# Splitting the lowering of the streamed `up_b` weight blocks between GpSimd subtraction and an accumulating DMA

A Trainium2 kernel in raw Bass, reviewed for correctness before it was run.

## The reference

~~~python
import math
import jax, jax.numpy as jnp
from jax import lax
import numpy as np
D_MODEL = 1024
BATCH = 1
SEQ = 512
DEPTH = 1
CHUNK = 64
HEAD_DIM = 64
N_HEADS_FOX = 8
N_HEADS_CHUNK = 8
WIDTH_FOX = N_HEADS_FOX * HEAD_DIM
WIDTH_CHUNK = N_HEADS_CHUNK * HEAD_DIM
LEFT_CHUNKS = 8
BAND_CHUNKS = LEFT_CHUNKS + 1
REL_CLIP = 128
Q_BLOCK = 128
D_FF = 2816
CONV_WIDTH = 3
LN_EPS = 1e-5
N_MOD = 6
PROJ_SIZES = (WIDTH_FOX, WIDTH_FOX, WIDTH_FOX, N_HEADS_FOX,
              WIDTH_CHUNK, WIDTH_CHUNK, WIDTH_CHUNK, D_MODEL, D_MODEL)
PROJ_COLS = sum(PROJ_SIZES)
def _layer_norm(x, gain=None, bias=None):
    xf = x.astype(jnp.float32)
    mu = jnp.mean(xf, axis=-1, keepdims=True)
    var = jnp.mean(jnp.square(xf - mu), axis=-1, keepdims=True)
    y = (xf - mu) * lax.rsqrt(var + LN_EPS)
    if gain is not None:
        y = y * gain.astype(jnp.float32) + bias.astype(jnp.float32)
    return y.astype(x.dtype)
def _forgetting_attention(q, k, v, f_logit):
    b, s, h, dh = q.shape
    n_blk = s // Q_BLOCK
    log_f = jax.nn.log_sigmoid(f_logit.astype(jnp.float32))
    cum = jnp.cumsum(log_f, axis=1).transpose(0, 2, 1)
    scale = 1.0 / math.sqrt(dh)
    k_pos = jnp.arange(s)
    q_blocks = q.reshape(b, n_blk, Q_BLOCK, h, dh).transpose(1, 0, 2, 3, 4)
    cum_blocks = cum.reshape(b, h, n_blk, Q_BLOCK).transpose(2, 0, 1, 3)
    neg = jnp.finfo(jnp.float32).min
    def block(args):
        qb, cq, i = args
        q_pos = i * Q_BLOCK + jnp.arange(Q_BLOCK)
        logits = jnp.einsum('bqhd,bkhd->bhqk', qb, k).astype(jnp.float32) * scale
        logits = logits + cq[:, :, :, None] - cum[:, :, None, :]
        mask = k_pos[None, :] <= q_pos[:, None]
        logits = jnp.where(mask[None, None], logits, neg)
        p = jax.nn.softmax(logits, axis=-1).astype(v.dtype)
        return jnp.einsum('bhqk,bkhd->bqhd', p, v)
    out = lax.map(block, (q_blocks, cum_blocks, jnp.arange(n_blk)))
    return out.transpose(1, 0, 2, 3, 4).reshape(b, s, h * dh)
def _chunk_band_attention(q, k, v, rel_table):
    b, s, h, dh = q.shape
    n_c = s // CHUNK
    band = BAND_CHUNKS * CHUNK
    qc = q.reshape(b, n_c, CHUNK, h, dh)
    pad = ((0, 0), (LEFT_CHUNKS, 0), (0, 0), (0, 0), (0, 0))
    kp = jnp.pad(k.reshape(b, n_c, CHUNK, h, dh), pad)
    vp = jnp.pad(v.reshape(b, n_c, CHUNK, h, dh), pad)
    band_idx = jnp.arange(n_c)[:, None] + jnp.arange(BAND_CHUNKS)[None, :]
    kb = kp[:, band_idx].reshape(b, n_c, band, h, dh)
    vb = vp[:, band_idx].reshape(b, n_c, band, h, dh)
    valid = jnp.repeat(band_idx >= LEFT_CHUNKS, CHUNK, axis=1)
    q_off = LEFT_CHUNKS * CHUNK + np.arange(CHUNK)
    rel = np.clip(q_off[:, None] - np.arange(band)[None, :], -REL_CLIP, REL_CLIP) + REL_CLIP
    bias = rel_table[:, rel].astype(jnp.float32)
    scale = 1.0 / math.sqrt(dh)
    logits = jnp.einsum('bcqhd,bckhd->bchqk', qc, kb).astype(jnp.float32) * scale
    logits = logits + bias[None, None]
    logits = jnp.where(valid[None, :, None, None, :], logits, jnp.finfo(jnp.float32).min)
    p = jax.nn.softmax(logits, axis=-1).astype(v.dtype)
    out = jnp.einsum('bchqk,bckhd->bcqhd', p, vb)
    return out.reshape(b, s, h * dh)
def _causal_depthwise_conv(u, w, bias):
    s = u.shape[1]
    up = jnp.pad(u, ((0, 0), (CONV_WIDTH - 1, 0), (0, 0)))
    y = bias
    for j in range(CONV_WIDTH):
        y = y + w[j] * up[:, j:j + s]
    return y
def first_inputs(seed: int = 0) -> dict:
    key = jax.random.key(seed)
    ks = jax.random.split(key, 20)
    beta = (8.0 * DEPTH) ** -0.25
    f32 = jnp.float32
    nrm = lambda k, shape: jax.random.normal(k, shape, f32)
    col_scale = np.concatenate([
        np.ones(2 * WIDTH_FOX), beta * np.ones(WIDTH_FOX), 0.5 * np.ones(N_HEADS_FOX),
        np.ones(2 * WIDTH_CHUNK), beta * np.ones(WIDTH_CHUNK), np.ones(2 * D_MODEL)]).astype(np.float32)
    w_in = nrm(ks[2], (DEPTH, D_MODEL, PROJ_COLS)) * (D_MODEL ** -0.5) * jnp.asarray(col_scale)
    b_f = jnp.linspace(1.0, 5.0, N_HEADS_FOX, dtype=f32)[None, :] + 0.1 * nrm(ks[3], (DEPTH, N_HEADS_FOX))
    rel_bias = 0.5 * nrm(ks[4], (DEPTH, N_HEADS_CHUNK, 2 * REL_CLIP + 1))
    w_br_fox = nrm(ks[5], (DEPTH, WIDTH_FOX, D_MODEL)) * WIDTH_FOX ** -0.5
    w_br_chunk = nrm(ks[6], (DEPTH, WIDTH_CHUNK, D_MODEL)) * WIDTH_CHUNK ** -0.5
    w_out = nrm(ks[7], (DEPTH, D_MODEL, D_MODEL)) * (D_MODEL ** -0.5) * beta
    w_up = nrm(ks[8], (DEPTH, D_MODEL, 2 * D_FF)) * D_MODEL ** -0.5
    conv_w = 0.3 * nrm(ks[9], (DEPTH, CONV_WIDTH, 2 * D_FF)) + jnp.array([0.0, 0.0, 1.0], f32)[None, :, None]
    conv_b = 0.01 * nrm(ks[10], (DEPTH, 2 * D_FF))
    w_down = nrm(ks[11], (DEPTH, D_FF, D_MODEL)) * (D_FF ** -0.5) * beta
    w_ada = 0.2 * nrm(ks[12], (DEPTH, D_MODEL, N_MOD * D_MODEL)) * D_MODEL ** -0.5
    b_ada = 0.01 * nrm(ks[13], (DEPTH, N_MOD * D_MODEL))
    ln1_g = 1.0 + 0.05 * nrm(ks[14], (DEPTH, D_MODEL))
    ln1_b = 0.01 * nrm(ks[15], (DEPTH, D_MODEL))
    ln2_g = 1.0 + 0.05 * nrm(ks[16], (DEPTH, D_MODEL))
    ln2_b = 0.01 * nrm(ks[17], (DEPTH, D_MODEL))
    x = nrm(ks[0], (BATCH, SEQ, D_MODEL))
    c = nrm(ks[1], (BATCH, D_MODEL))
    return {"x": x, "c": c, "w_in": w_in, "b_f": b_f, "rel_bias": rel_bias,
            "w_br_fox": w_br_fox, "w_br_chunk": w_br_chunk, "w_out": w_out,
            "w_up": w_up, "conv_w": conv_w, "conv_b": conv_b, "w_down": w_down,
            "w_ada": w_ada, "b_ada": b_ada, "ln1_g": ln1_g, "ln1_b": ln1_b,
            "ln2_g": ln2_g, "ln2_b": ln2_b}
def first_block(x, c, w_in, b_f, rel_bias, w_br_fox, w_br_chunk, w_out, w_up, conv_w,
              conv_b, w_down, w_ada, b_ada, ln1_g, ln1_b, ln2_g, ln2_b):
    alpha = (2.0 * DEPTH) ** 0.25
    b, s, _ = x.shape
    split_points = list(np.cumsum(PROJ_SIZES)[:-1])
    cond = jax.nn.silu(c)
    for l in range(DEPTH):
        mod = cond @ w_ada[l] + b_ada[l]
        sh1, sc1, g1, sh2, sc2, g2 = jnp.split(mod[:, None, :], N_MOD, axis=-1)
        h = _layer_norm(x) * (1.0 + sc1) + sh1
        proj = h @ w_in[l]
        q_a, k_a, v_a, f_a, q_c, k_c, v_c, gate_a, gate_c = jnp.split(proj, split_points, axis=-1)
        heads_a = lambda t: t.reshape(b, s, N_HEADS_FOX, HEAD_DIM)
        heads_c = lambda t: t.reshape(b, s, N_HEADS_CHUNK, HEAD_DIM)
        o_a = _forgetting_attention(heads_a(q_a), heads_a(k_a), heads_a(v_a), f_a + b_f[l])
        o_c = _chunk_band_attention(heads_c(q_c), heads_c(k_c), heads_c(v_c), rel_bias[l])
        merged = (jax.nn.sigmoid(gate_a) * (o_a @ w_br_fox[l])
                  + jax.nn.sigmoid(gate_c) * (o_c @ w_br_chunk[l]))
        mix = merged @ w_out[l]
        x = _layer_norm(alpha * x + (1.0 + g1) * mix, ln1_g[l], ln1_b[l])
        h = _layer_norm(x) * (1.0 + sc2) + sh2
        u = _causal_depthwise_conv(h @ w_up[l], conv_w[l], conv_b[l])
        a, val = jnp.split(u, 2, axis=-1)
        y = (jax.nn.silu(a) * val) @ w_down[l]
        x = _layer_norm(alpha * x + (1.0 + g2) * y, ln2_g[l], ln2_b[l])
    return x
DEPTH_2 = 2
N_MIXERS = 2
N_META = 16
N_HEADS = 16
QK_NOPE_DIM = 64
QK_ROPE_DIM = 32
QK_HEAD_DIM = QK_NOPE_DIM + QK_ROPE_DIM
V_HEAD_DIM = 64
Q_LORA_RANK = 384
KV_LORA_RANK = 256
ROPE_THETA = 10000.0
POOL_WINDOWS = (2, 4, 8, 16)
N_POOL_GROUPS = len(POOL_WINDOWS)
POOL_GROUP_DIM = D_MODEL // N_POOL_GROUPS
NORM_EPS = 1e-6
N_MLA_LAYERS = len(range(0, DEPTH_2, N_MIXERS))
N_POOL_LAYERS = DEPTH_2 - N_MLA_LAYERS
def rmsnorm(x, g):
    xf = x.astype(jnp.float32)
    y = xf * lax.rsqrt(jnp.mean(xf * xf, axis=-1, keepdims=True) + NORM_EPS)
    return (y * g.astype(jnp.float32)).astype(x.dtype)
def rope_tables(length):
    inv = 1.0 / (ROPE_THETA ** (jnp.arange(0, QK_ROPE_DIM, 2, dtype=jnp.float32) / QK_ROPE_DIM))
    ang = jnp.arange(length, dtype=jnp.float32)[:, None] * inv[None, :]
    return jnp.cos(ang), jnp.sin(ang)
def apply_rope(x, cos, sin):
    xf = x.astype(jnp.float32)
    x1, x2 = jnp.split(xf, 2, axis=-1)
    c = cos[None, :, None, :]
    s = sin[None, :, None, :]
    return jnp.concatenate([x1 * c - x2 * s, x2 * c + x1 * s], axis=-1).astype(x.dtype)
def mla_mixer(h, w_dqkv, q_norm, w_uq, kv_norm, w_ukv, w_o, cos, sin):
    B, L, _ = h.shape
    a = h @ w_dqkv
    c_q, c_kv, k_rope = jnp.split(a, [Q_LORA_RANK, Q_LORA_RANK + KV_LORA_RANK], axis=-1)
    c_q = rmsnorm(c_q, q_norm)
    c_kv = rmsnorm(c_kv, kv_norm)
    q = (c_q @ w_uq).reshape(B, L, N_HEADS, QK_HEAD_DIM)
    q = jnp.concatenate([q[..., :QK_NOPE_DIM], apply_rope(q[..., QK_NOPE_DIM:], cos, sin)], axis=-1)
    kv = (c_kv @ w_ukv).reshape(B, L, N_HEADS, QK_NOPE_DIM + V_HEAD_DIM)
    k_nope, v = jnp.split(kv, [QK_NOPE_DIM], axis=-1)
    k_rope = apply_rope(k_rope[:, :, None, :], cos, sin)
    k = jnp.concatenate([k_nope, jnp.broadcast_to(k_rope, (B, L, N_HEADS, QK_ROPE_DIM))], axis=-1)
    scale = QK_HEAD_DIM ** -0.5
    outs = []
    for start in range(0, L, Q_BLOCK):
        end = start + Q_BLOCK
        qb = q[:, start:end]
        kb = k[:, :end]
        vb = v[:, :end]
        s = jnp.einsum('bqhd,bkhd->bhqk', qb, kb).astype(jnp.float32) * scale
        mask = jnp.arange(start, end)[:, None] >= jnp.arange(end)[None, :]
        s = jnp.where(mask[None, None], s, -jnp.inf)
        p = jax.nn.softmax(s, axis=-1).astype(vb.dtype)
        outs.append(jnp.einsum('bhqk,bkhd->bqhd', p, vb))
    o = jnp.concatenate(outs, axis=1).reshape(B, L, N_HEADS * V_HEAD_DIM)
    return o @ w_o
def pool_mixer(h, w_group, scale):
    B, L, D = h.shape
    hf = h.astype(jnp.float32).reshape(B, L, N_POOL_GROUPS, POOL_GROUP_DIM)
    csum = jnp.cumsum(hf, axis=1)
    t = jnp.arange(1, L + 1, dtype=jnp.float32)
    means = []
    for g, w in enumerate(POOL_WINDOWS):
        cg = csum[:, :, g, :]
        prev = jnp.pad(cg[:, :L - w], ((0, 0), (w, 0), (0, 0)))
        cnt = jnp.minimum(t, float(w))[None, :, None]
        means.append((cg - prev) / cnt)
    pooled = jnp.stack(means, axis=2)
    mixed = (pooled - hf).astype(h.dtype)
    y = jnp.einsum('blgc,gcd->blgd', mixed, w_group).reshape(B, L, D)
    return y * scale
def conv_ffn(h, w_up, conv_w, conv_b, w_down):
    L = h.shape[1]
    u = h @ w_up
    up = jnp.pad(u, ((0, 0), (CONV_WIDTH - 1, 0), (0, 0)))
    u = conv_b + sum(conv_w[j] * up[:, j:j + L] for j in range(CONV_WIDTH))
    gate, val = jnp.split(u, 2, axis=-1)
    return (jax.nn.silu(gate) * val) @ w_down
def second_inputs(seed: int = 0) -> dict:
    key = jax.random.key(seed)
    ks = jax.random.split(key, 24)
    f32 = jnp.float32
    def nrm(k, shape, fan_in):
        return jax.random.normal(k, shape, f32) * (fan_in ** -0.5)
    def gain(k, shape, s=0.05):
        return 1.0 + s * jax.random.normal(k, shape, f32)
    return {
        "x": jax.random.normal(ks[0], (BATCH, SEQ, D_MODEL), f32),
        "meta_tokens": jax.random.normal(ks[1], (N_META, D_MODEL), f32),
        "norm_mix_pre": gain(ks[2], (DEPTH_2, D_MODEL)),
        "norm_mix_post": gain(ks[3], (DEPTH_2, D_MODEL)),
        "norm_ffn_pre": gain(ks[4], (DEPTH_2, D_MODEL)),
        "norm_ffn_post": gain(ks[5], (DEPTH_2, D_MODEL)),
        "mla_w_dqkv": nrm(ks[6], (N_MLA_LAYERS, D_MODEL, Q_LORA_RANK + KV_LORA_RANK + QK_ROPE_DIM), D_MODEL),
        "mla_q_norm": gain(ks[7], (N_MLA_LAYERS, Q_LORA_RANK)),
        "mla_w_uq": nrm(ks[8], (N_MLA_LAYERS, Q_LORA_RANK, N_HEADS * QK_HEAD_DIM), Q_LORA_RANK),
        "mla_kv_norm": gain(ks[9], (N_MLA_LAYERS, KV_LORA_RANK)),
        "mla_w_ukv": nrm(ks[10], (N_MLA_LAYERS, KV_LORA_RANK, N_HEADS * (QK_NOPE_DIM + V_HEAD_DIM)), KV_LORA_RANK),
        "mla_w_o": nrm(ks[11], (N_MLA_LAYERS, N_HEADS * V_HEAD_DIM, D_MODEL), N_HEADS * V_HEAD_DIM),
        "pool_w_group": nrm(ks[12], (N_POOL_LAYERS, N_POOL_GROUPS, POOL_GROUP_DIM, POOL_GROUP_DIM), POOL_GROUP_DIM),
        "pool_scale": gain(ks[13], (N_POOL_LAYERS, D_MODEL), 0.1),
        "ffn_w_up": nrm(ks[14], (DEPTH_2, D_MODEL, 2 * D_FF), D_MODEL),
        "ffn_conv_w": nrm(ks[15], (DEPTH_2, CONV_WIDTH, 2 * D_FF), CONV_WIDTH),
        "ffn_conv_b": 0.01 * jax.random.normal(ks[16], (DEPTH_2, 2 * D_FF), f32),
        "ffn_w_down": nrm(ks[17], (DEPTH_2, D_FF, D_MODEL), D_FF),
    }
def second_block(x, meta_tokens, norm_mix_pre, norm_mix_post, norm_ffn_pre, norm_ffn_post,
              mla_w_dqkv, mla_q_norm, mla_w_uq, mla_kv_norm, mla_w_ukv, mla_w_o,
              pool_w_group, pool_scale, ffn_w_up, ffn_conv_w, ffn_conv_b, ffn_w_down):
    B, S, D = x.shape
    L = N_META + S
    L_pad = -(-L // Q_BLOCK) * Q_BLOCK
    meta = jnp.broadcast_to(meta_tokens.astype(x.dtype)[None], (B, N_META, D))
    h = jnp.concatenate([meta, x, jnp.zeros((B, L_pad - L, D), x.dtype)], axis=1)
    cos, sin = rope_tables(L_pad)
    for i in range(DEPTH_2):
        j = i // N_MIXERS
        a = rmsnorm(h, norm_mix_pre[i])
        if i % N_MIXERS == 0:
            m = mla_mixer(a, mla_w_dqkv[j], mla_q_norm[j], mla_w_uq[j], mla_kv_norm[j],
                          mla_w_ukv[j], mla_w_o[j], cos, sin)
        else:
            m = pool_mixer(a, pool_w_group[j], pool_scale[j])
        h = h + rmsnorm(m, norm_mix_post[i])
        f = conv_ffn(rmsnorm(h, norm_ffn_pre[i]), ffn_w_up[i], ffn_conv_w[i], ffn_conv_b[i], ffn_w_down[i])
        h = h + rmsnorm(f, norm_ffn_post[i])
    return h[:, N_META:L]
def setup_inputs(seed=0):
    out = dict(first_inputs(seed))
    for name, value in second_inputs(seed + 1).items():
        if name != "x":
            out[name + "_2"] = value
    return out
def reference(
    x, c, w_in, b_f, rel_bias, w_br_fox, w_br_chunk, w_out, w_up, conv_w, conv_b, w_down, w_ada,
    b_ada, ln1_g, ln1_b, ln2_g, ln2_b, meta_tokens_2, norm_mix_pre_2, norm_mix_post_2,
    norm_ffn_pre_2, norm_ffn_post_2, mla_w_dqkv_2, mla_q_norm_2, mla_w_uq_2, mla_kv_norm_2,
    mla_w_ukv_2, mla_w_o_2, pool_w_group_2, pool_scale_2, ffn_w_up_2, ffn_conv_w_2,
    ffn_conv_b_2, ffn_w_down_2,
):
    x = first_block(
        x, c, w_in, b_f, rel_bias, w_br_fox, w_br_chunk, w_out, w_up, conv_w, conv_b, w_down,
        w_ada, b_ada, ln1_g, ln1_b, ln2_g, ln2_b,
    )
    return second_block(
        x, meta_tokens_2, norm_mix_pre_2, norm_mix_post_2, norm_ffn_pre_2, norm_ffn_post_2,
        mla_w_dqkv_2, mla_q_norm_2, mla_w_uq_2, mla_kv_norm_2, mla_w_ukv_2, mla_w_o_2,
        pool_w_group_2, pool_scale_2, ffn_w_up_2, ffn_conv_w_2, ffn_conv_b_2, ffn_w_down_2,
    )
_drawn_inputs = setup_inputs
def setup_inputs(seed=0):
    import zlib
    import numpy as np
    out = dict(_drawn_inputs(seed))
    spreads = {}
    factors = {'rel_bias': 2.98, 'conv_b': 5.038, 'b_ada': 2.886, 'ffn_conv_b_2': 5.217}
    for name, (base, spread) in spreads.items():
        noise = np.random.default_rng([zlib.crc32(name.encode()), seed]).standard_normal(out[name].shape)
        drawn = base * np.exp(spread * noise) if base else spread * noise
        out[name] = __import__('jax').numpy.asarray(drawn.astype(out[name].dtype))
    for name, factor in factors.items():
        out[name] = (out[name] * factor).astype(out[name].dtype)
    return out
~~~

## The kernel before

This version passed the check below.

Parts that the change does not touch are left out, as marked.

~~~python
from contextlib import ExitStack
import concourse.bass as bass
from concourse import mybir
P = 128
D = 1024
KD = D // P
S1 = 512
META = 16
S2 = S1 + META
H1 = 8
H2 = 16
FF = 2816
KF = FF // P
QB = 128
RQ, RKV = 384, 256
NOPE, ROPE = 64, 32
POOLS = (2, 4, 8, 16)
ALPHA = 2.0 ** 0.25
LN_EPS, RMS_EPS = 1e-5, 1e-6
BLK = 1024
C_PAD = P - META
SHIFT = 16
RING = 4
# ... lines 24 to 26 left out
ALU = mybir.AluOpType
ACT = mybir.ActivationFunctionType
AX = mybir.AxisListType
ds = bass.ds
STAGES = [
# ... lines 32 to 36 left out
DOWN_ROWS = (1,) * (24 - KF) + (2,) * (KF - 12)
# ... lines 38 to 41 left out
NBLK = _n
NSTREAM = NBLK + RING
BATCH = {
# ... lines 45 to 52 left out
NB = {name: b for name, b, _ in STAGES}
FULL0, FREE0, _f, _u = {}, {}, 0, [0, 0, 0, 0]
TAILS = {"wo": (1, 4), "down_b": (1, 4), "pool": (0, 8), "down_c": (1, 4)}
# ... lines 56 to 59 left out
TAIL_N = {name: j for j, name in enumerate(TAILS)}
# ... lines 61 to 68 left out
FREE_END = list(_u)
# ... lines 70 to 76 left out
ATT = {"mla": (TILES2, KEYS2, S2, H2 // 2, 256)}
ORDER2 = ((0, 1, 2, 3, 4), (0, 1, 2, 4, 3))
V_PAIR = 3 * 64
V_TILE = H2 // 2 * V_PAIR
# ... lines 81 to 84 left out
V_HEAD = 64 + 1
HALF2 = 272
COL2 = 512 - HALF2
HALVES = ((0, HALF2), (HALF2, S2))
FIRST = {"up_c": META - 2, "down_c": META}
POOL_TILES = (((0, META), (META, P), (META + P, P)), ((HALF2, P), (HALF2 + P, P)))
BAND = P + 16
# ... lines 92 to 99 left out
NVEC = _v
SET_UP = 14
ADA_ORDER = (1, 0, 2, 3, 4, 5)
ADA_PE = (5, 6, 7)
ADA_DVE = KD - len(ADA_PE)
def program(nc, xT, meta, stream, ada, vecs, consts, rel, rope, yT):
    with ExitStack() as ctx:
        def sb(name, cols, dt=F32):
            return ctx.enter_context(nc.sbuf_tensor(name, [P, cols], dt))
        def region(*tensors):
            with ExitStack() as over:
                return [over.enter_context(nc.sbuf_tensor(n, [P, c], dt)) for n, c, dt in tensors]
        def sem(name):
            return ctx.enter_context(nc.semaphore(name))
        X = sb("X", KD * S2)
        w_raw = sb("w_raw", RING * BLK)
        w_hi = sb("w_hi", RING * BLK, F32R)
        w_lo = sb("w_lo", RING * BLK, F32R)
        work = sb("work", 4 * S2)
        RS = sb("RS", S2)
# ... lines 120 to 131 left out
        lnw = sb("lnw", 2 * 8 * KD + WIDE1)
        lnc = sb("lnc", 2 * 8 + 2 + 2 * KD)
        st = sb("st", 2 * 32)
        (m_out,) = region(("m_out", KD * S2, F32))
        V2, kr = region(("V2", 5 * V_TILE, F32), ("kr", S2, F32))
        (_, sqx) = region(("over_H_hi", KD * S2, F32), ("sqx", KD * S2, F32))
        H_hi = sb("H_hi", KD * S2, F32R)
        H_lo = sb("H_lo", KD * S2, F32R)
        (_, QK, XC, ada_w, ada_acc) = region(
            ("shift", SHIFT, F32), ("QK", 16 * S1, F32), ("XC", KD * S2, F32), ("ada_w", KD * D, F32),
            ("ada_acc", D, F32))
        (_, _, V_all, rel_raw, rel_hi, rel_lo, q_hi, q_lo, k_hi, k_lo, PT1, ON1, _, sel_bf, F_bf, F_tmp) = region(
            ("shift_", SHIFT, F32), ("over_QK", 16 * S1, F32), ("V_all", NQ1 * H1 * 2 * V_HEAD + 63, F32), ("rel_raw", 2 * 256, F32), ("rel_hi", 2 * 2 * 256, F32R), ("rel_lo", 2 * 2 * 256, F32R),
            ("q_hi", S1, F32R), ("q_lo", S1, F32R), ("k_hi", 2 * S1, F32R), ("k_lo", 2 * S1, F32R),
            ("PT1", 2 * 2 * S1, F32), ("ON1", 8 * P, F32), ("free_", 897, F32), ("sel_bf", 8 * P, BF16), ("F_bf", S1, BF16),
            ("F_tmp", S1, BF16))
        (O_split, mg_hi, mg_lo, gate, acc) = region(
            ("O_split", SHIFT + 16 * S1, F32R), ("mg_hi", KD * S1, F32R), ("mg_lo", KD * S1, F32R),
            ("gate", 4 * S1, F32), ("acc", 4 * S1, F32))
        mid_hi, mid_lo = region(("mid_hi", KF * S2, F32R), ("mid_lo", KF * S2, F32R))
        (Q2, K2, c_hi, c_lo, cos_t, sin_t) = region(
            ("Q2", H2 * S2, F32), ("K2", KD * S2, F32), ("c_hi", 5 * S2 + C_PAD, F32R),
            ("c_lo", 5 * S2 + C_PAD, F32R), ("cos_t", S2, F32), ("sin_t", S2, F32))
        (_, _, PT2, O2, _, q2_hi, q2_lo, k2_hi, k2_lo) = region(
            ("over_Q2", H2 * S2, F32), ("over_K2", KD * S2, F32), ("PT2", 2 * 4 * S2, F32), ("O2", S2, F32),
            ("over_c", 2560 - S2, F32), ("q2_hi", 2 * S2, F32R), ("q2_lo", 2 * S2, F32R),
            ("k2_hi", 2 * S2, F32R), ("k2_lo", 2 * S2, F32R))
        (OQ_lo, OK_hi) = region(("OQ_lo", H2 * S2 - SHIFT, F32R), ("OK_hi", SHIFT + KD * S2, F32R))
        (_, up_w_hi, up_w_lo) = region(("over_wo", (H2 + KD) * S2, F32), ("up_w_hi", RING * BLK, F32R),
                                       ("up_w_lo", RING * BLK, F32R))
        (_, up1_w_hi, up1_w_lo) = region(("shift1", SHIFT, F32), ("up1_w_hi", RING * BLK, F32R),
                                         ("up1_w_lo", RING * BLK, F32R))
        own_room = {"up_a": (up1_w_hi, up1_w_lo), "up_b": (up_w_hi, up_w_lo)}
        z_all, band_w = region(("z_all", 5 * D, F32), ("band_w", 4 * P, F32))
        (_, bands) = region(("over_mid", 2 * KF * S2, F32), ("bands", 3 * BAND, F32))
        PS = ctx.enter_context(nc.psum_tensor("PS", [P, 4, 2 * 512], F32))
        w_in = [sem(f"w_in{i}") for i in range(RING)]
        w_hi_ok, w_lo_ok = sem("w_hi_ok"), sem("w_lo_ok")
        w_used = sem("w_used")
        full = sem("full")
        free = [sem(f"free{i}") for i in range(4)]
        x_in = [sem(f"x_in{k}") for k in range(KD)]
        meta_in, vec_in = sem("meta_in"), sem("vec_in")
        cst_in, set_up, tab_in = sem("cst_in"), sem("set_up"), sem("tab_in")
        dve, act = sem("dve_step"), sem("act_step")
        ada_in = [sem(f"ada_in{i}") for i in range(KD)]
        def ada_slot(c):
            return 2 if isinstance(c, int) and c == 1 else 0
        def ada_sum(c):
            return QK[:, 0:D] if isinstance(c, int) and c == 1 else ada_acc[:, :]
        ada_used, ada_pe, ada_mm, cond_ok = sem("ada_used"), sem("ada_pe"), sem("ada_mm"), sem("cond_ok")
        shift_ok = sem("shift_ok")
        n_mean, n_xc, n_sq, n_sq_used, n_ln, n_r0, n_rs = (
            sem(s) for s in ("n_mean", "n_xc", "n_sq", "n_sq_used", "n_ln", "n_r0", "n_rs"))
        sq4_ok, sum4_ok = sem("sq4_ok"), sem("sum4_ok")
        xa_ok = sem("xa_ok")
        lnw_ok, meta_ok = sem("lnw_ok"), sem("meta_ok")
        t_ok, t_hi, h_ok = sem("t_ok"), sem("t_hi"), sem("h_ok")
        f_z, f_ln, f_ok = sem("f_z"), sem("f_ln"), sem("f_ok")
        q_ok = sem("q_ok")
        kr_ok, rope_hi, rope_lo = sem("kr_ok"), sem("rope_hi"), sem("rope_lo")
        kh_ok, kl_ok, qh_ok, ql_ok = sem("kh_ok"), sem("kl_ok"), sem("qh_ok"), sem("ql_ok")
        rel_in, rel_ok, rh_ok, rl_ok = sem("rel_in"), sem("rel_ok"), sem("rh_ok"), sem("rl_ok")
        s1_full, nmax1_ok, p1_ok = sem("s1_full"), sem("nmax1_ok"), sem("p1_ok")
        pt1_full, pt1_act, pt1_dve, pv1_done = sem("pt1_full"), sem("pt1_act"), sem("pt1_dve"), sem("pv1_done")
        inv1_ok, on1_ok, ot1_full = sem("inv1_ok"), sem("on1_ok"), sem("ot1_full")
        o1_hi, o1_lo = sem("o1_hi"), sem("o1_lo")
        stg_hi, stg_lo = sem("stg_hi"), sem("stg_lo")
        s_full, nmax_ok = sem("s_full"), sem("nmax_ok")
        p_ok = sem("p_ok")
        pt_full, pt_ok = sem("pt_full"), sem("pt_ok")
        pv_done = sem("pv_done")
        ln_ok, inv_ok, o_ok, fin_ok = sem("ln_ok"), sem("inv_ok"), sem("o_ok"), sem("fin_ok")
        pt0_ok, two_ok = sem("pt0_ok"), sem("two_ok")
        pieces_ok = sem("pieces_ok")
        o_hi, o_lo = sem("o_hi"), sem("o_lo")
        a_ok, mh_ok, ml_ok = sem("a_ok"), sem("mh_ok"), sem("ml_ok")
        y_ok, s_ok, mid_ok, midh_ok, midl_ok = (sem(s) for s in ("y_ok", "s_ok", "mid_ok", "midh_ok", "midl_ok"))
        out_done = sem("out_done")
# ... lines 211 to 296 left out
        def z_done(eng, i):
            if i == 4:
                eng.wait_ge(w_used, BLK0["pool"] + 2 + RING)
            else:
                eng.wait_ge(zt_ok, (3, 1, 2, 4)[i])
# ... lines 302 to 336 left out
        def wait_half(eng, name, s, i):
# ... lines 338 to 342 left out
            elif m < 3:
                eng.wait_ge(tail_ok[1], {"wo": 0, "down_b": 3, "down_c": 14}[name] + m + 1)
            else:
                eng.wait_ge(w_used, BLK0[name] + 2 * NB[name] + RING)
# ... lines 347 to 354 left out
        class Chain:
# ... lines 356 to 360 left out
            def wait(self, back=0):
                n = self.base + self.k - back
                self.eng.wait_ge(self.s, n if self.g is None else self.g * self.per + n)
            def turn(self, g, per):
                self.base, self.k, self.g, self.per = self.base + self.k, 0, g, per
            def end(self, turns):
                assert self.k == self.per, (self.k, self.per)
                self.base, self.k, self.g = self.base + turns * self.per, 0, None
# ... lines 369 to 413 left out
        TURNED = (slice(64, P), slice(0, 64))
        PLAIN = (slice(0, 64), slice(64, P))
# ... lines 416 to 455 left out
        def _(sp):
            for k in range(KD):
                sp.dma_start(X[:, k * S2 + META:(k + 1) * S2], xT[k]).then_inc(x_in[k], 16)
            def load_w(n, slot, at=None):
                if at is None:
                    at = n if n > BLK0["forget"] else (n + 1) % (BLK0["forget"] + 1)
                sp.wait_ge(w_lo_ok, n + 1)
                sp.dma_start(w_raw[:, slot * BLK:(slot + 1) * BLK],
                             stream[ds(at, 1)].rearrange("a p c -> p (a c)")).then_inc(w_in[slot], 16)
# ... lines 465 to 518 left out
        def _(pe):
# ... lines 520 to 533 left out
            def batch(name, bi, g, n, blocks, tiles, kks, cols, x, T, h_ready=None, between=None, place=None):
                done = 0
                for bi_, b in enumerate(blocks):
                    slot = (BLK0[name] + b) % RING
                    kk = kks[bi_] if isinstance(kks, tuple) else kks
                    pe.wait_ge(w_lo_ok, n + (b + 1 + RING))
                    for m in range(tiles):
                        if bi_ == 0:
# ... lines 542 to 736 left out
            def ada_turn(c):
# ... lines 738 to 745 left out
                else:
                    pe.wait_ge(ada_used, c * KD + (2 * ADA_DVE - KD))
                ada_rows(c, ada_sum(c), ones[:, :], not first, True).then_inc(ada_mm, 1)
            ada_turn(0)
            ada_turn(1)
# ... lines 751 to 760 left out
            with pe.Fori(0, 2) as g:
                for b in range(4):
                    slot = (BLK0["v"] + b) % RING
                    pe.wait_ge(w_lo_ok, g * 4 + (BLK0["v"] + b + 1 + RING))
                    for t in range(4):
                        if b == 0:
# ... lines 767 to 798 left out
            def w_ready(n):
                pe.wait_ge(w_lo_ok, n + 1 + RING)
            def half_block(name, b, s, rows, k0, x, start, stop, begin_tile=None, told=0, teller=None, h_wait=None,
                           cuts=None, aside=None):
# ... lines 803 to 806 left out
                for m in range(4):
                    if begin_tile is not None:
                        begin_tile(m)
                    for k in range(rows):
                        if m == 0 and h_wait is not None:
                            h_wait(k0 + k)
                        xh, xl = x(k0 + k)
# ... lines 814 to 1001 left out
            def pool_norm(s, k):
                pe.wait_ge(sqx_ok[s], TAIL_N["down_b"] * KD + k + 1)
                for i, (t0, _) in enumerate(POOL_TILES[s]):
                    o = 512 * s + i * P
# ... lines 1006 to 1009 left out
            def pool_tiles(s):
                for k in range(KD):
                    if s == 0 and k % 4 == 0:
                        pe.wait_ge(w_hi_ok, BLK0["pool"] + k // 4 + 1)
                    pe.wait_ge(xh_ok[s], TAIL_N["down_b"] * KD + k + 1)
                    for i in ((3, 4) if s else (1, 2)):
                        if s and k == 0:
# ... lines 1017 to 1033 left out
            def pool_square(s, m):
                pe.wait_ge(sqm_ok[s], TAIL0["pool"] + m + 1)
                last = pe.matmul(psum_half(0, s), ones[:, :], hf(sqx, m, s), start=m == 0, stop=m == 7)
                if m == 7:
                    last.then_inc(sum_ok[s], 1)
            def pool_half(s):
# ... lines 1040 to 1042 left out
                for m in range(8):
                    if s == 0 and m >= 2:
                        pe.wait_ge(mo_a, TAIL0["pool"] + m - 2 + 1)
                    elif s and m == 2:
                        pe.wait_ge(mo_a, TAIL0["pool"] + 8)
                    elif s and m >= 3:
                        wait_half_out(pe, "pool", 1, m - 3)
                    g, out = m // 2, pool_ps(m, s)
                    if s == 0:
# ... lines 1052 to 1094 left out
            for g in range(2):
                for b in range(4):
                    slot = (BLK0["uq"] + b) % RING
                    if g == 0 and b == 1:
                        wait_out(pe, "dqkv", 0, 3)
                        norm(2, S2, None, False, None, bank=3, square_of=lambda k: ht(K2, 2 + k, S2))
                    pe.wait_ge(w_lo_ok, g * 4 + (BLK0["uq"] + b + 1 + RING))
                    for j in range(2):
                        m = (2 * b + j) % 4
# ... lines 1104 to 1113 left out
            for b in range(2):
                slot = (BLK0["uk"] + b) % RING
                pe.wait_ge(w_lo_ok, BLK0["uk"] + b + 1 + RING)
                for m in range(4):
                    begin("uk", b, m, 0)
# ... lines 1119 to 1125 left out
            for b in range(2):
                slot = (BLK0["uv"] + b) % RING
                pe.wait_ge(w_lo_ok, BLK0["uv"] + b + 1 + RING)
                for t in range(5):
                    begin("uv", b, t, 0)
                    t0 = KEYS2[t][0]
                    for k in range(2):
                        wr = slice(slot * BLK + k * 512, slot * BLK + k * 512 + 512)
                        cs = slice((3 + k) * S2 + t0, (3 + k) * S2 + t0 + P)
                        for j, (l, r) in enumerate(((c_lo, w_hi), (c_hi, w_lo), (c_hi, w_hi))):
                            last = pe.matmul(PS[:, t % 4, 0:512], l[:, cs], r[:, wr],
                                             start=k == 0 and j == 0, stop=k == 1 and j == 2)
                    if t < 4:
                        last.then_inc(full, 1)
                last.then_inc(w_used, 1)
            for k in range(4):
                pe.wait_ge(free[k], FREE0["wo"][k] + 1)
            attention2()
            def ox2(k):
                return OK_hi[:, SHIFT + k * S2:SHIFT + (k + 1) * S2], ht(OQ_lo, 2 * k, S2)
            def ffn2(up, down, mid0):
                with pe.Fori(1, 11) as g:
                    batch(up, 0, g, g * 4 + BLK0[up], range(4), 4, 2, 4, hx(S2), S2)
                batch(down, 0, 0, BLK0[down], range(12), 4, DOWN_ROWS, 4, mid(S2), S2, (midl_ok, mid0 + 1))
                tail(down, mid(S2), DOWN_ROWS)
            def wo_place(m):
                if m in (1, 3):
                    pe.wait_ge(o_ok, 2 + 2 * H2)
            batch("wo", 0, 0, BLK0["wo"], range(4), 4, 2, 4, ox2, S2, (o_lo, 0), None, wo_place)
            tail("wo", ox2, (2,) * 4)
            sum_x_squares("wo", 0)
            sum_squares("wo", 1)
            head("up_b", "wo", 0, 0)
            head("up_b", "wo", 1, 0)
            ffn2("up_b", "down_b", KF)
            pool_tiles(0)
            pool_tiles(1)
            pool_half(0)
            pool_half(1)
            head("up_c", "pool", 0, KD)
            head("up_c", "pool", 1, KD)
            ffn2("up_c", "down_c", 2 * KF)
            sum_squares("down_c", 1)
        @block.gpsimd
        def _(gp):
            gp.sem_inc(w_lo_ok, RING)
            gp.sem_inc(fin_ok, 2)
            def lower(n, slot):
                gp.wait_ge(w_hi_ok, n + 1)
                o = slice(slot * BLK, (slot + 1) * BLK)
                gp.tensor_tensor(w_lo[:, o], w_raw[:, o], w_hi[:, o].bitcast(F32), ALU.subtract)\
                  .then_inc(w_lo_ok, 1)
            def lower_pieces(name, a=0, b=RING, told=True):
                for n in range(BLK0[name] + a, BLK0[name] + b):
                    gp.wait_ge(w_hi_ok, n + 1)
                    for j in range(4):
                        o = slice(n % RING * BLK + j * 256, n % RING * BLK + (j + 1) * 256)
                        ins = gp.tensor_tensor(w_lo[:, o], w_raw[:, o], w_hi[:, o].bitcast(F32), ALU.subtract)
                    if told:
                        ins.then_inc(w_lo_ok, 1)
                if not told:
                    ins.then_inc(pieces_ok, 1)
            def lower_ahead(name):
                hi, lo = own_room[name]
                for n in range(BLK0[name], BLK0[name] + RING):
                    gp.wait_ge(w_hi_ok, n + 1)
                    o = slice(n % RING * BLK, (n % RING + 1) * BLK)
                    gp.tensor_tensor(lo[:, o], w_raw[:, o], hi[:, o].bitcast(F32), ALU.subtract).then_inc(w_lo_ok, 1)
            def lower_blocks(a, b):
                while a % RING and a < b:
                    lower(a, a % RING)
                    a += 1
                turns = (b - a) // RING
                if turns:
                    with gp.Fori(0, turns) as g:
                        for j in range(RING):
                            lower(g * RING + (a + j), j)
                for n in range(a + turns * RING, b):
                    lower(n, n % RING)
            def lower_heads1():
                def split_q(p, i):
                    n = NQ1 * p + i
                    o = slice(i * QB, (i + 1) * QB)
                    if p:
                        gp.wait_ge(s1_full, NQ1 * (p - 1) + i + 1)
                        gp.tensor_copy(q_hi[:, o], q_raw1(p, i)).then_inc(qh_ok, 1)
                    gp.wait_ge(qh_ok, n + 1)
                    gp.tensor_tensor(q_lo[:, o], q_raw1(p, i), q_hi[:, o].bitcast(F32), ALU.subtract)\
                      .then_inc(ql_ok, 1)
                def split_k(p):
                    if p >= 2:
                        gp.wait_ge(s1_full, NQ1 * (p - 1))
# ... lines 1218 to 1241 left out
            def lower_doubled(n):
                slot = n % RING
                gp.wait_ge(w_hi_ok, n + 1)
                parts = zip(doubled(w_lo, n, slot), doubled(w_raw, n, slot), doubled(w_hi, n, slot))
                for i, ((lo, _), (_, raw), (hi, _)) in enumerate(parts):
                    ins = gp.tensor_tensor(lo, raw, hi.bitcast(F32), ALU.subtract)
                    if i == 3:
                        ins.then_inc(w_lo_ok, 1)
            def lower_qk2(p, par):
                for j, name in enumerate(("q", "k")):
# ... lines 1252 to 1257 left out
            def finish_o2(p, late):
                c = slice(256, S2) if late else slice(0, 256)
                gp.wait_ge(o_ok, part2(p, 1, late) + 2)
                if not late:
                    gp.wait_ge(o_hi, p + 1)
                gp.tensor_tensor(half2[:, c], half2[:, c], twice2[:, c], ALU.mult).then_inc(two_ok, 1)
                gp.wait_ge(two_ok, p * 2 + (late + 1))
                gp.tensor_tensor(O2[:, c], twice2[:, c], half2[:, c], ALU.subtract).then_inc(fin_ok, 1)
            def lower_o2(p):
                gp.wait_ge(o_hi, p + 2)
                gp.tensor_tensor(OQ_lo[:, ds(p * (2 * S2), S2)], O2[:, :],
                                 OK_hi[:, ds(p * S2 + SHIFT, S2)].bitcast(F32), ALU.subtract).then_inc(o_lo, 1)
            lower_blocks(0, BLK0["merge"])
            lower_heads1()
            lower_blocks(BLK0["merge"] + RING, BLK0["up_a"])
            lower_ahead("up_a")
            lower_blocks(BLK0["up_a"] + RING, BLK0["dqkv"])
            lower_pieces("dqkv")
            lower_blocks(BLK0["dqkv"] + RING, BLK0["uq"])
            for n in range(BLK0["uq"], BLK0["uk"]):
                lower_doubled(n)
            lower_blocks(BLK0["uk"], BLK0["wo"])
            gp.wait_ge(w_lo_ok, BLK0["wo"] + RING)
            for par, rows in enumerate(TURNED):
                gp.wait_ge(rope_hi, par + 1)
                gp.tensor_tensor(k2_lo[rows, par * S2:(par + 1) * S2], kr[rows, :],
                                 k2_hi[rows, par * S2:(par + 1) * S2].bitcast(F32), ALU.subtract)\
                  .then_inc(rope_lo, 1)
                gp.wait_ge(rope_lo, par + 1)
            lower_blocks(BLK0["wo"], BLK0["wo"] + 2)
            gp.wait_ge(w_lo_ok, BLK0["wo"] + 2 + RING)
            lower_qk2(0, 0)
            lower_blocks(BLK0["wo"] + 2, BLK0["wo"] + 4)
            lower_qk2(0, 1)
            lower_qk2(1, 0)
            lower_qk2(1, 1)
            with gp.Fori(1, H2 // 2 - 1) as p:
                finish_o2(p - 1, 0)
                lower_qk2(p + 1, 0)
                finish_o2(p - 1, 1)
                lower_qk2(p + 1, 1)
                lower_o2(p - 1)
            for p in (H2 // 2 - 2, H2 // 2 - 1):
                finish_o2(p, 0)
                finish_o2(p, 1)
                lower_o2(p)
            def lower_one(name, b):
                lower(BLK0[name] + b, (BLK0[name] + b) % RING)
            def add_x(name, s):
                j = TAIL_N[name]
                for k in range(KD):
                    gp.wait_ge(wm_ok[s], j * KD + k + 1)
                    x = hf(X, k, s, name)
                    gp.tensor_tensor(x, x, hf(work, k % 2, s, name), ALU.add).then_inc(xh_ok[s], 1)
            lower_blocks(BLK0["wo"] + RING, BLK0["up_b"])
            lower_ahead("up_b")
            add_x("wo", 1)
            lower_blocks(BLK0["up_b"] + RING, BLK0["pool"])
            lower_pieces("up_c", 0, 2, False)
            gp.wait_ge(pieces_ok, 1)
            gp.wait_ge(w_used, BLK0["pool"] + 2 + RING)
            gp.sem_inc(w_lo_ok, 4)
            lower_pieces("up_c", 2, 4)
            add_x("pool", 1)
            lower_blocks(BLK0["up_c"] + 4, NBLK)
        @block.scalar
        def _(act_):
            cnt_ = {"sq": 0, "xc": 0, "ln": 0, "t": 0, "four": 0}
            chain = Chain(act_, act)
            act_.sem_inc(p_ok, 2)
            def log_and_exp():
                act_.preload_act_table_set("natural_log_exp_and_others")
            def copy(out, in_, scale=1.0):
                return act_.activation(out, in_, ACT.Copy, scale=scale)
            def upper(name, b, g=0):
                n = BLK0[name] + b
                slot = n % RING
                per = NB[name]
                act_.wait_ge(w_in[slot], g * (16 * per // RING) + 16 * (n // RING + 1))
                act_.wait_ge(w_used, g * per + (n + 1))
                if isinstance(g, int) and BLK0["uq"] <= n + g * per < BLK0["uk"]:
                    for i, ((out, _), (_, raw)) in enumerate(zip(doubled(w_hi, n, slot), doubled(w_raw, n, slot))):
                        ins = copy(out, raw)
                        if i == 3:
                            ins.then_inc(w_hi_ok, 1)
                else:
                    o = slice(slot * BLK, (slot + 1) * BLK)
                    copy(w_hi[:, o], w_raw[:, o]).then_inc(w_hi_ok, 1)
            def stage(name, g=0, take=None, done=0):
                b = RING + done
                for bi, (_, end, _) in enumerate(BATCH[name]):
                    while b < end + RING:
                        upper(name, b, g)
                        b += 1
                    if take is not None:
                        take(bi)
                while b < NB[name] + RING:
                    upper(name, b, g)
                    b += 1
            def loop(name, turns, take=None, per=0):
                with act_.Fori(0, turns) as g:
                    chain.turn(g, per)
                    stage(name, g, None if take is None else lambda bi: take(g, bi))
                chain.end(turns)
            def norm(n, T, eps, src, ready, mean=False):
                if cnt_["t"]:
                    act_.wait_ge(h_ok, cnt_["t"])
                bufs = 4 if mean else 2
                for k in range(n):
                    if mean:
                        cnt_["xc"] += 1
                        act_.wait_ge(n_xc, cnt_["xc"])
                    else:
                        ready(k)
                    if k >= bufs:
                        act_.wait_ge(n_sq_used, cnt_["sq"] + 1 - bufs)
                    act_.activation(ht(work, k % bufs, T), src(k), ACT.Square).then_inc(n_sq, 1)
                    cnt_["sq"] += 1
                deviation(n, T, eps)
            def deviation(n, T, eps, bank=0, t=None):
                ln, r0 = t if t is not None else (ht(work, 2, T), ht(work, 3, T))
                act_.wait_ge(n_sq_used, cnt_["sq"])
                cnt_["ln"] += 1
                act_.activation(ln, psumT(bank, T), ACT.Ln, bias=v1("eps", eps), scale=1.0 / (n * P)).then_inc(n_ln, 1)
                act_.wait_ge(n_ln, cnt_["ln"])
                act_.activation(r0, ln, ACT.Exp, scale=-0.5).then_inc(n_r0, 1)
            def take_first(name):
                if name == "down_b":
                    act_.wait_ge(band_ok, 1)
                cnt_["four"] += 1
                def take(_):
                    for m in range(4):
                        wait_tile(act_, name, 0, m)
                        tile = full_row(m_out, m, name)
                        copy(tile, PS[:, m, COL2 + FIRST.get(name, 0):COL2 + S2]).then_inc(out_sem(name, 0, m), 1)
                        wait_out(act_, name, 0, m)
                        if m == 0:
# ... lines 1395 to 1397 left out
            def upper_ahead(before, name, i):
# ... lines 1399 to 1402 left out
                o = slice(slot * BLK, (slot + 1) * BLK)
                copy(own_room[name][0][:, o], w_raw[:, o]).then_inc(w_hi_ok, 1)
            def last_uppers(name):
                for b in range(RING, NB[name]):
# ... lines 1407 to 1409 left out
            def take_half(name, s):
                if s == 0:
                    act_.wait_ge(sum4_ok, cnt_["four"])
                for i in range(4):
                    wait_half(act_, name, s, i)
                    act_.activation(hf(work, i, s, name), psum_half(i, s, name), ACT.Square).then_inc(sqm_ok[s], 1)
                    copy(hf(m_out, i + 4, s, name), psum_half(i, s, name)).then_inc(free[i] if s else mo_a, 1)
            def root(s, c, name=None):
                act_.wait_ge(sum_ok[s], c)
# ... lines 1419 to 1427 left out
            def round_h(s, base, k):
                act_.wait_ge(th_ok[s], base + k + 1)
                copy(hf(H_hi, k, s), hf(work, k % 2, s)).then_inc(hi_ok[s], 1)
            def grow_pool(b):
                n = BLK0["pool"] + b
                slot = n % RING
                act_.wait_ge(w_in[slot], 16 * (n // RING + 1))
                for kk in range(4):
                    w = w_raw[:, slot * BLK + kk * 256:slot * BLK + (kk + 1) * 256]
                    ins = copy(w, w, v1("mix_pre", KD + 4 * b + kk))
                ins.then_inc(w_hi_ok, 1)
            def root_pool(s):
                act_.wait_ge(sum_ok[s], 4)
# ... lines 1441 to 1443 left out
            def take_z(i):
# ... lines 1445 to 1448 left out
                z_done(act_, i)
                copy(z_tile(i)[0:tn], PS[0:tn, z_psum(i), :], zroot(i)[0:tn]).then_inc(zh_ok, 1)
            def square_out(s, m):
                wait_half(act_, "pool", s, m)
                act_.activation(hf(sqx, m, s), pool_ps(m, s), ACT.Square, scale=v1("pool_scale", m))\
                    .then_inc(sqm_ok[s], 1)
            def take_out(m):
                copy(hf(m_out, m, 1), pool_ps(m, 1), v1("pool_scale", m)).then_inc(free[m % 4], 1)
            def split(n, T, hi, scale=None, shift=None):
                for k in range(n):
                    cnt_["t"] += 1
                    act_.wait_ge(t_ok, cnt_["t"])
                    if scale is not None:
# ... lines 1462 to 1464 left out
                        chain.wait()
                    copy(hi(k), ht(work, k % 2, T)).then_inc(t_hi, 1)
            def round_q1(p, i):
                copy(q_hi[:, i * QB:(i + 1) * QB], q_raw1(p, i)).then_inc(qh_ok, 1)
            def round_k1(p):
                copy(k_part1(k_hi, p), k_raw1(p)).then_inc(kh_ok, 1)
            def load_rel1(p):
                if p > FOX1:
# ... lines 1473 to 1476 left out
            def attention1():
# ... lines 1478 to 1484 left out
                def weights(n):
                    act_.wait_ge(pt1_full, 2 * n + 1)
                    if n >= 2:
                        act_.wait_ge(pv1_done, n - 1)
                    copy(pt_part1(n, 0), pt_psum1(n, 0)).then_inc(pt1_act, 1)
                def take_out(p):
                    act_.wait_ge(ot1_full, p + 1)
                    copy(o_split1(p, 0), o_turned1()).then_inc(o1_hi, 1)
                for n in range(STEPS1):
                    p, i = divmod(n, NQ1)
# ... lines 1495 to 1504 left out
            def stage_head(p, par, j):
                name = ("q", "k")[j]
                copy(head_part(name, par, 1), head_raw(name, p, par)).then_inc(stg_hi, 1)
            def attention2():
                pairs, U = H2 // 2, 10
# ... lines 1510 to 1523 left out
                def round_o(p):
                    act_.wait_ge(fin_ok, p * 2 + 4)
                    copy(OK_hi[:, ds(p * S2 + SHIFT, S2)], O2[:, :]).then_inc(o_hi, 1)
                def weights(p, t, first):
                    par = t // 5
                    act_.wait_ge(pt_full, p * U + (t + 3))
                    if not first:
                        act_.wait_ge(pv_done, part2(p, par, 0, 2))
                    copy(pt2(par, 0, 0, QB), PS[:, 2, 512 * (t % 2):512 * (t % 2) + QB]).then_inc(pt0_ok, 1)
                def step(p, t, first, last):
                    par, pos = divmod(t, 5)
# ... lines 1535 to 1589 left out
            def grow_x():
                for k in range(KD):
                    copy(x1(k), x1(k), ALPHA).then_inc(xa_ok, 1)
            def squares1(l, s, ks=range(KD)):
                for k in ks:
# ... lines 1595 to 1607 left out
            def take_row1(l, s, i):
                act_.wait_ge(row1_ok, value1(l, s, i))
                to = {2: h1(RS, 0, s), 3: gate[:, s * HALF1:(s + 1) * HALF1], 4: h1(work, 3, s)}[i]
                copy(to, spread1(i, s)).then_inc(rc1_ok, 1)
            def affine1(s, k):
                act_.wait_ge(z1_ok, tile1(1, s, k))
# ... lines 1614 to 1618 left out
            def round1(l, s, k):
                act_.wait_ge(t1_ok, tile1(l, s, k))
                w = h1(work, k % 2, s)
                if l == 0:
                    chain.done(act_.activation(w, w, ACT.Identity, bias=mod[:, 24 + k:25 + k], scale=modp[:, 32 + k:33 + k]))
                    chain.wait()
                copy(h1(H_hi, k, s), w).then_inc(hi1_ok, 1)
            def norm1(name):
                l = NORMS1[name]
# ... lines 1628 to 1696 left out
            def take_merge(g, bi):
                for m in range(4):
# ... lines 1699 to 1706 left out
                    if bi == 3:
                        act_.wait_ge(a_ok, g * 4 + (4 + m + 1))
                        copy(mg_hi[:, ds((g * 4 + m) * S1, S1)], acc[:, m * S1:(m + 1) * S1]).then_inc(mh_ok, 1)
            loop("merge", 2, take_merge)
            log_and_exp()
# ... lines 1712 to 1720 left out
            def behind_up():
# ... lines 1722 to 1725 left out
                act_.wait_ge(meta_ok, 5 + KD)
                copy(metas(H_hi), RS[:, 256:256 + KD * META].rearrange("p (k t) -> p k t", k=KD)).then_inc(meta_ok, 1)
            ffn("up_a", "down_a", S1, 0, 0, behind_first, behind_up)
            act_.wait_ge(meta_ok, 15)
# ... lines 1730 to 1757 left out
            def take_uqs(g, bi):
                take_uq(g, bi, 0)
                if (g, bi) == (0, 1):
                    for k in range(2):
                        cnt_["t"] += 1
                        act_.wait_ge(t_ok, cnt_["t"])
                        copy(ht(c_hi, 3 + k, S2), ht(K2, 2 + k, S2)).then_inc(t_hi, 1)
                take_uq(g, bi, 1)
                if (g, bi) == (0, 0):
# ... lines 1767 to 1769 left out
            def take_uk(bi):
                for m in range(4):
                    wait_tile(act_, "uk", bi, m)
                    copy(ht(K2, 4 * bi + m, S2), psum2(m)).then_inc(out_sem("uk", bi, m), 1)
                if bi == 0:
                    for par, rows in enumerate(TURNED):
                        act_.wait_ge(kr_ok, 2 * par + 2)
                        copy(k2_hi[rows, par * S2:(par + 1) * S2], kr[rows, :]).then_inc(rope_hi, 1)
            stage("uk", 0, take_uk)
            wait_out(act_, "uq", 0, 0)
# ... lines 1780 to 1847 left out
        def _(v):
# ... lines 1849 to 1855 left out
            v.sem_inc(ml_ok, 4)
            def loop(turns, per, body):
                with v.Fori(0, turns) as g:
                    chain.turn(g, per)
# ... lines 1860 to 2477 left out
            def take_out(m):
                v.wait_ge(sqm_ok[0], TAIL0["pool"] + m + 1)
                v.tensor_scalar(hf(m_out, m, 0), pool_ps(m, 0), v1("pool_scale", m), None, ALU.mult).then_inc(mo_a, 1)
            def take_dqkv(bi, m, dst):
# ... lines 2482 to 2658 left out
def kernel(**inputs):
# ... lines 2660 to 2684 left out
    args = {n: nc.dram_tensor(n, a.shape, mybir.dt.from_np(a.dtype), kind="ExternalInput").ap()
            for n, a in arrays.items()}
    yT = nc.dram_tensor("yT", (KD, P, S1), F32, kind="ExternalOutput").ap()
# ... lines 2688 to 2691 left out
~~~

## The change

GpSimd forms the low part of every streamed `up_b` weight block as `w_raw - w_hi`, and this paces the `up_b` product. For the odd ring slots of the `up_b` loop, ScalarE now also writes `w_lo = -round(w_raw)`, and an accumulating DMA from the GpSimd queue adds `w_raw`, which leaves the same low part. The even slots keep the GpSimd subtraction, so half of the lowering work moves to the DMA engines. Every block still raises `w_lo_ok` once, so PE and the weight loads keep their waits.

~~~diff
--- before.py
+++ after.py
@@ -167,8 +167,9 @@
         PS = ctx.enter_context(nc.psum_tensor("PS", [P, 4, 2 * 512], F32))
         w_in = [sem(f"w_in{i}") for i in range(RING)]
         w_hi_ok, w_lo_ok = sem("w_hi_ok"), sem("w_lo_ok")
         w_used = sem("w_used")
+        lo_in = sem("lo_in")
         full = sem("full")
         free = [sem(f"free{i}") for i in range(4)]
         x_in = [sem(f"x_in{k}") for k in range(KD)]
         meta_in, vec_in = sem("meta_in"), sem("vec_in")
@@ -1174,8 +1175,28 @@
                 gp.wait_ge(w_hi_ok, n + 1)
                 o = slice(slot * BLK, (slot + 1) * BLK)
                 gp.tensor_tensor(w_lo[:, o], w_raw[:, o], w_hi[:, o].bitcast(F32), ALU.subtract)\
                   .then_inc(w_lo_ok, 1)
+            def lower_by_dma(n, slot, turn):
+                gp.wait_ge(w_hi_ok, n + 1)
+                o = slice(slot * BLK, (slot + 1) * BLK)
+                gp.dma_start(w_lo[:, o].bitcast(F32), w_raw[:, o], accum_op=ALU.add).then_inc(lo_in, 16)
+                gp.wait_ge(lo_in, 16 * turn)
+                gp.sem_inc(w_lo_ok, 1)
+            def lower_both(a, b):
+                while a < BLK0["up_b"] + 2 * RING or a % RING:
+                    lower(a, a % RING)
+                    a += 1
+                turns = (b - a) // RING
+                with gp.Fori(0, turns) as g:
+                    for j in range(RING):
+                        n = g * RING + (a + j)
+                        if j % 2:
+                            lower_by_dma(n, j, g * 2 + (j // 2 + 1))
+                        else:
+                            lower(n, j)
+                for n in range(a + turns * RING, b):
+                    lower(n, n % RING)
             def lower_pieces(name, a=0, b=RING, told=True):
                 for n in range(BLK0[name] + a, BLK0[name] + b):
                     gp.wait_ge(w_hi_ok, n + 1)
                     for j in range(4):
@@ -1311,9 +1332,10 @@
                     gp.tensor_tensor(x, x, hf(work, k % 2, s, name), ALU.add).then_inc(xh_ok[s], 1)
             lower_blocks(BLK0["wo"] + RING, BLK0["up_b"])
             lower_ahead("up_b")
             add_x("wo", 1)
-            lower_blocks(BLK0["up_b"] + RING, BLK0["pool"])
+            lower_both(BLK0["up_b"] + RING, BLK0["down_b"])
+            lower_blocks(BLK0["down_b"], BLK0["pool"])
             lower_pieces("up_c", 0, 2, False)
             gp.wait_ge(pieces_ok, 1)
             gp.wait_ge(w_used, BLK0["pool"] + 2 + RING)
             gp.sem_inc(w_lo_ok, 4)
@@ -1341,9 +1363,13 @@
                         if i == 3:
                             ins.then_inc(w_hi_ok, 1)
                 else:
                     o = slice(slot * BLK, (slot + 1) * BLK)
-                    copy(w_hi[:, o], w_raw[:, o]).then_inc(w_hi_ok, 1)
+                    if name == "up_b" and slot % 2 and not isinstance(g, int):
+                        copy(w_hi[:, o], w_raw[:, o])
+                        copy(w_lo[:, o], w_raw[:, o], -1.0).then_inc(w_hi_ok, 1)
+                    else:
+                        copy(w_hi[:, o], w_raw[:, o]).then_inc(w_hi_ok, 1)
             def stage(name, g=0, take=None, done=0):
                 b = RING + done
                 for bi, (_, end, _) in enumerate(BATCH[name]):
                     while b < end + RING:
~~~

## The check

The check is the build for the chip, then a run in the instruction-level simulator with its race detector on. The run must end, and the outputs must be finite and agree with the reference within bounds. The ways it can end:

A. it passes
B. a data race: two accesses to the same memory (SBUF, PSUM or DRAM) that nothing orders, a PSUM bank conflict among them
C. a semaphore race: a wait that different increments can meet, or an increment or clear that is not ordered with a wait and can change what the wait sees
D. deadlock or hang: instructions wait on each other for ever, whether the build finds the cycle, the simulator stops, or the run times out
E. NaN or inf turns up in an output or on the way
F. wrong values: finite, but they differ from the reference by more than the check allows
G. a read of memory that was never written or still holds another tile's data, or an access out of bounds
H. the build refuses the kernel: no space, an operand or instruction that the hardware rules do not allow, or a check of the builder such as low-precision accumulation
I. the chip stops the program with an error

## The review, before the run

**Which blocks take which path.** `ffn2` runs PE turns 1 to 10 after the head, four blocks a turn, so `up_b` has 44 blocks. `stage` runs one ring ahead: a trip with register `g` stages blocks `4g+4` to `4g+7`, and `g = 1..10` covers blocks 8 to 47.

`lower_both` starts at block 4. It uses `lower` up to block 8 and on to a ring boundary, so `j` equals the slot. Every DMA block then lies in 8..43 and has an odd slot, where ScalarE has seeded `w_lo`. This assumes that the ScalarE loop, which is not shown, starts at 1 as PE's does.

Blocks 44 to 47 belong to `down_b`. Their odd slots are seeded too, but plain `lower` overwrites them after `w_hi_ok`. Safe.

**ScalarE's new write to `w_lo`.** It follows `act_.wait_ge(w_used, g * per + (n + 1))`. With the ring offset this means PE has used block n-4 in that slot, and PE had waited for that block's lowering. The second copy carries `w_hi_ok`, and ScalarE is in order, so it covers the first copy. Safe if `w_lo_ok` is sound.

**`lo_in`.** There are two DMAs a turn, 16 each. The waits are `16*(2g+1)` and `16*(2g+2)`, and each DMA is waited for before the next is issued. The counts match on every trip, and no two transfers share the semaphore in flight.

**Numerics.** Rounding is symmetric, so the seed is `-hi`. `raw - hi` is exact in fp32 and short enough to need no further rounding. Safe.

**Build rules.** Accumulate is issued from GpSimd, as the DMA page of the Trainium skill requires. The bitcast makes both sides F32, so there is no cast. The remaining doubt is that an F32R matmul operand now has an F32-typed last writer, which a verifier that demands rounded producers could refuse.

**Deadlock.** GpSimd waits only for its own DMA and for `w_hi_ok`. ScalarE waits for `w_used` as before. No new cycle.

**`w_lo_ok`: the place that deserves the least trust.** The semaphore now has two kinds of increment inside one loop. `lower(n, 0)` attaches `.then_inc(w_lo_ok, 1)` to a `tensor_tensor`, which fires on completion. The next block does `gp.wait_ge(lo_in, 16 * turn)` and then `gp.sem_inc(w_lo_ok, 1)`, a standalone increment.

Nothing between them waits for the subtraction. The waits on `w_hi_ok` and `lo_in` prove that ScalarE has staged block n+1 and that its DMA has landed. Neither depends on block n's subtraction. The PSUM page of the Trainium skill states that a sequencer instruction waits only for earlier work to be dispatched, so a standalone increment is no completion signal.

Take block n in slot 0. PE waits for `n + 1 + RING`. That value can be reached by the subtraction of n, or by the `sem_inc` for n+1 while the subtraction is still writing. PE would then read an unfinished `w_lo` slot. SP's `sp.wait_ge(w_lo_ok, n + 1)` has the same weakness and could refill `w_raw` under the subtraction. Slots 2 and 3 repeat the pattern, twice a turn.

In time the DMA of 512 KiB takes about 3 µs, against about 2.2 µs for the subtraction. The simulated order is therefore probably right and the values correct, but that is timing and not ordering.

The older code guards the same situation. `lower_pieces("up_c", 0, 2, False)` is followed by `gp.wait_ge(pieces_ok, 1)` before its `gp.sem_inc(w_lo_ok, 4)`. The new path has no such wait. A `gp.wait_ge(w_lo_ok, n + RING)` before the increment would close it.

Chances: A 28%, B 5%, C 44%, D 2%, E 1%, F 4%, G 1%, H 14%, I 1%.

Forecast: C.

## The result

The version failed with a semaphore race.

~~~text
SemaphoreRace: Pool (I-10409) increments semaphore 105:w_lo_ok from 165 to 166 and is not ordered after SP (I-15797)'s wait for it >= 163, which can be met by Pool (I-10384) (incremented it to 163) and also by this update: on hardware the wait may pass after either.
~~~

## The repair

A later version passed the same check. Against the failing version:

~~~diff
--- before.py
+++ after.py
@@ -162,19 +162,19 @@
         (_, up1_w_hi, up1_w_lo) = region(("shift1", SHIFT, F32), ("up1_w_hi", RING * BLK, F32R),
                                          ("up1_w_lo", RING * BLK, F32R))
         own_room = {"up_a": (up1_w_hi, up1_w_lo), "up_b": (up_w_hi, up_w_lo)}
         z_all, band_w = region(("z_all", 5 * D, F32), ("band_w", 4 * P, F32))
         (_, bands) = region(("over_mid", 2 * KF * S2, F32), ("bands", 3 * BAND, F32))
         PS = ctx.enter_context(nc.psum_tensor("PS", [P, 4, 2 * 512], F32))
         w_in = [sem(f"w_in{i}") for i in range(RING)]
         w_hi_ok, w_lo_ok = sem("w_hi_ok"), sem("w_lo_ok")
         w_used = sem("w_used")
-        lo_in = sem("lo_in")
+        lo_in, neg_seen = sem("lo_in"), sem("neg_seen")
         full = sem("full")
         free = [sem(f"free{i}") for i in range(4)]
         x_in = [sem(f"x_in{k}") for k in range(KD)]
         meta_in, vec_in = sem("meta_in"), sem("vec_in")
         cst_in, set_up, tab_in = sem("cst_in"), sem("set_up"), sem("tab_in")
         dve, act = sem("dve_step"), sem("act_step")
         ada_in = [sem(f"ada_in{i}") for i in range(KD)]
         def ada_slot(c):
             return 2 if isinstance(c, int) and c == 1 else 0
@@ -1172,32 +1172,34 @@
             gp.sem_inc(w_lo_ok, RING)
             gp.sem_inc(fin_ok, 2)
             def lower(n, slot):
                 gp.wait_ge(w_hi_ok, n + 1)
                 o = slice(slot * BLK, (slot + 1) * BLK)
                 gp.tensor_tensor(w_lo[:, o], w_raw[:, o], w_hi[:, o].bitcast(F32), ALU.subtract)\
                   .then_inc(w_lo_ok, 1)
             def lower_by_dma(n, slot, turn):
                 gp.wait_ge(w_hi_ok, n + 1)
+                gp.sem_inc(neg_seen, 1)
                 o = slice(slot * BLK, (slot + 1) * BLK)
                 gp.dma_start(w_lo[:, o].bitcast(F32), w_raw[:, o], accum_op=ALU.add).then_inc(lo_in, 16)
-                gp.wait_ge(lo_in, 16 * turn)
+                gp.wait_ge(lo_in, turn)
+                gp.wait_ge(w_lo_ok, n + RING)
                 gp.sem_inc(w_lo_ok, 1)
             def lower_both(a, b):
                 while a < BLK0["up_b"] + 2 * RING or a % RING:
                     lower(a, a % RING)
                     a += 1
                 turns = (b - a) // RING
                 with gp.Fori(0, turns) as g:
                     for j in range(RING):
                         n = g * RING + (a + j)
                         if j % 2:
-                            lower_by_dma(n, j, g * 2 + (j // 2 + 1))
+                            lower_by_dma(n, j, g * 32 + (16 * (j // 2) + 16))
                         else:
                             lower(n, j)
                 for n in range(a + turns * RING, b):
                     lower(n, n % RING)
             def lower_pieces(name, a=0, b=RING, told=True):
                 for n in range(BLK0[name] + a, BLK0[name] + b):
                     gp.wait_ge(w_hi_ok, n + 1)
                     for j in range(4):
                         o = slice(n % RING * BLK + j * 256, n % RING * BLK + (j + 1) * 256)
~~~

## Which parts matter

Each of these was run through the same check:

- only the part of the repair at lines 171 to 171 (from `lo_in = sem("lo_in")`) of the failing version: failed with a semaphore race, as before
- only the part of the repair at lines 1194 to 1194 (from `lower_by_dma(n, j, g * 2 + (j // 2 + 1))`) of the failing version: deadlocked ("DeadlockException: Deadlock detected! / simulate(): machine quiescent with 40 timeline(s) still parked — deadlock: /   core 0 I-10409: parked on SemWait { wait: SyncWait { sync_type: semaphore, id: 107, ant_name: Some("lo_in"), wait_mode: sem_ge_reg, wait_value: None, wait_reg: Some("Pool_tmp_10406") }, receive_overhead_ns: 8 }")
- the repair without its part at lines 1181 to 1183 (from `o = slice(slot * BLK, (slot + 1) * BLK)`) of the failing version: deadlocked ("DeadlockException: Deadlock detected! / simulate(): machine quiescent with 40 timeline(s) still parked — deadlock: /   core 0 I-10409: parked on SemWait { wait: SyncWait { sync_type: semaphore, id: 107, ant_name: Some("lo_in"), wait_mode: sem_ge_reg, wait_value: None, wait_reg: Some("Pool_tmp_10406") }, receive_overhead_ns: 8 }")
- the repair without its part at lines 1194 to 1194 (from `lower_by_dma(n, j, g * 2 + (j // 2 + 1))`) of the failing version: failed with a semaphore race ("SemaphoreRace: Pool (I-10409) waits for semaphore $107 lo_in >= 1, which can be met part-way through Pool (I-10402) (incremented it to 16): on hardware the wait may pass before all of it has landed.")

## Why

**The fault.** `w_lo_ok` counts lowered blocks, and in the `up_b` loop it gains a second kind of producer.

- In `lower`, the increment rides on the `tensor_tensor` and fires when the subtraction completes.
- In `lower_by_dma`, the increment is a standalone `gp.sem_inc(w_lo_ok, 1)` behind `gp.wait_ge(lo_in, 16 * turn)`. That wait proves that the DMA has landed. It does not prove that the subtractions issued before it have completed.

**The arithmetic.** The semaphore starts at `RING` = 4, so finishing block n brings it to n + 5.

- The step from 165 to 166 is block 161, which lies in slot 1 and so takes the DMA path.
- The step to 163 is block 158, in slot 2, by subtraction. I-10384 is numbered before I-10409. If numbers follow code order, block 158 was lowered before the loop body and block 161 belongs to trip 0, with `a` = 160.
- SP's wait for 163 is `sp.wait_ge(w_lo_ok, n + 1)` with n = 162. It guards the refill of `w_raw` slot 2, which block 158's subtraction reads.

What is proved when the `sem_inc` for block 161 runs? SP loaded block 161 only after `w_lo_ok` reached 162. ScalarE staged it after that load, and the DMA followed `w_hi_ok`. So 162 is certain and 163 is not.

If block 158's subtraction were still open, the standalone increment would itself raise 162 to 163 and release SP. These are the two updates in the message. In the simulated run the order was the right one, and the checker objects that nothing enforces it.

PE's waits have the same weakness. Its wait of 165 for block 160 could be met by 164 plus the `sem_inc`.

**The repair.** `gp.wait_ge(w_lo_ok, n + RING)` holds block 161's increment until the count is 165, so blocks 158 to 160 have completed. The increment can then meet no wait below 166. By this count it should cure the fault, since for block 161 it waits on increments that fire at completion.

**The other lines.** Passing `g * 32 + (16 * (j // 2) + 16)` and waiting for `turn` gives the same values as `16 * turn` before: 16 and 32 on trip 0. It is a rewrite in two halves that must go together.

- With only the call changed, the first wait becomes 16 × 16 = 256. The `dma_start` just before it adds 16. Every later `dma_start` stands behind that wait on the same engine, so Pool parks for ever.
- The repair without lines 1181 to 1183 leaves the same mismatch and the same deadlock.
- The repair without the changed call waits for `lo_in >= 1`, which part of a DMA's 16 can meet, hence the race on `lo_in`.

Those three failures show only that the halves belong together. Declaring `neg_seen` alone left the race as before.

**Not settled.** No run has the new `w_lo_ok` wait alone in the failing version. That is the smallest repair the arithmetic supports, and it is not run. No printed line waits on `neg_seen`, and no run removes only its increment. The failing run shows one report, so whether that increment answers a further complaint is open.

## On a chip

If nothing on the chip holds Pool's DMA behind its earlier subtractions, SP could then refill a `w_raw` slot still being read, or PE could read an unfinished `w_lo` slot, giving wrong values without an error. Nothing shown measures how often the timing would allow it; the DMA's latency may usually hide it.

## The review in hindsight

The forecast was right, and for the right cause. The deciding step was to separate the two kinds of increment on `w_lo_ok`, and to ask what `gp.wait_ge(lo_in, 16 * turn)` proves: "Neither depends on block n's subtraction." The comparison with `pieces_ok` before `gp.sem_inc(w_lo_ok, 4)` pointed the same way, and the wait it proposed, `gp.wait_ge(w_lo_ok, n + RING)`, is in the repair.

It stopped one step short in the counting. It worked the case through PE's wait on the block just before the DMA block and gave SP one sentence. Following the chain back from `sp.wait_ge(w_lo_ok, n + 1)` would have shown that the load of a DMA block proves only a count of n + 1. For block 161 three earlier subtractions are therefore open, and SP's next refill, with PE's wait for block 158, is the lowest wait exposed, at 163. SP's is the one the tool named.

Its statement that the one wait "would close it" is not tested alone by any run.

## What to carry to other kernels

When one semaphore is raised both by engine instructions on completion and by a standalone `sem_inc`, check that the `sem_inc` waits until every earlier increment has landed. A wait on some other semaphore, such as a DMA's, need not order it: check which completions that semaphore's increment follows. Write down the highest count that the waits already passed prove, and look for any waiter between that count and the new value. When a wait's value is rescaled, change the caller and the wait together: here one half alone gave a deadlock, and the other a wait that part of a DMA's 16 could meet.
